# Gated long-convolution layer, then rotary grouped-query attention, with adaptive modulation

A Trainium2 kernel in Tile, and a series of changes to it. Each change is traced through the code, then its result is given.

The kernel normalizes `x` and `ctxt`, transposes and modulates them into `h_hi`/`h_lo` and `hc_hi`/`hc_lo`, and projects them with matmuls split into a high and a low part. A loop over eight channel groups `g` builds filters in `kfilter`, transforms them in `kdft` and the signal in `fwd`, multiplies the spectra, and stores the gated result to DRAM scratch. After an output projection, the second layer forms keys, values and queries and runs attention over eight head pairs. TensorE does the matmuls and transposes into PSUM, while VectorE, ScalarE and GpSimd split and scale, and the first two evacuate PSUM. Data dependencies between tiles order the engines, and each tag's slots pass on only when the earlier tile's accesses are done.

## The inputs

The reference program's inputs, by name, type and shape:

~~~text
x: float32 [1, 512, 1024]
c: float32 [1, 1024]
ctx: float32 [1, 256, 1024]
c_ctx: float32 [1024]
norm_g: float32 [2, 1024]
ada_w: float32 [2, 1024, 3072]
ada_b: float32 [2, 3072]
hy_w_in: float32 [1, 1024, 8192]
hy_conv_w: float32 [1, 3, 6144]
hy_conv_b: float32 [1, 6144]
hy_fw1: float32 [1, 33, 64]
hy_fb1: float32 [1, 64]
hy_fw2: float32 [1, 64, 64]
hy_fb2: float32 [1, 64]
hy_fw3: float32 [1, 64, 64]
hy_fb3: float32 [1, 64]
hy_fw4: float32 [1, 64, 4096]
hy_freq: float32 [1, 64]
hy_d: float32 [1, 2048]
hy_w_out: float32 [1, 2048, 1024]
at_w_in: float32 [1, 1024, 5120]
at_q_g: float32 [1, 128]
at_k_g: float32 [1, 128]
at_w_out: float32 [1, 2048, 1024]
~~~

## The kernel

This version passes the check below. Parts that the changes do not touch are left out, as marked.

~~~python
import math
from contextlib import ExitStack
import numpy as np
import concourse.bass as bass
import concourse.tile as tile
from concourse import mybir
from concourse._compat import with_exitstack
from concourse.masks import make_identity
F32 = mybir.dt.float32
F32R = mybir.dt.float32r
AF = mybir.ActivationFunctionType
ALU = mybir.AluOpType
AX = mybir.AxisListType
PSUM = bass.MemoryType.PSUM
DRAM = bass.MemoryType.DRAM
P = 128
DM = 1024
KD = DM // P
EH = 2048
NCH = EH // P
LL = 512
LC = 256
T = LL + LC
NH = 16
NKV = 4
HD = 128
EPS = 1e-6
TWO_PI_INV = 1.0 / (2.0 * math.pi)
MAGIC = 1.5 * 2.0 ** 23
def _two_pi_parts():
    a = 2.0 * math.pi
    out = []
    for _ in range(2):
        m, e = math.frexp(a)
        q = math.floor(m * 2 ** 12) / 2 ** 12 * 2.0 ** e
        out.append(q)
        a -= q
    out.append(float(np.float32(a)))
    return out
TP1, TP2, TP3 = _two_pi_parts()
PI_SAFE = float(np.nextafter(np.float32(math.pi), np.float32(0)))
@with_exitstack
def hybrid_kernel(ctx: ExitStack, tc: tile.TileContext, x, c, ctxt, c_ctx, norm_g, ada_w, ada_b,
                  hy_w_in, hy_conv_w, hy_conv_b, fw1, fb1, fw2, fb2, fw3, fb3, fw4, freq, hy_d,
                  hy_w_out, at_w_in, at_q_g, at_k_g, at_w_out,
                  k_fhi, k_flo, k_i, k_khi, k_klo, k_z, k_dec, k_rope, out, dbg=None):
    nc = tc.nc
    V, S, G, TE = nc.vector, nc.scalar, nc.gpsimd, nc.tensor
    dbg = dbg or {}
    def pool(name, bufs=1, space=None, side=None):
        kw = {} if space is None else {"space": space}
        if side:
            kw["side"] = side
        if space is not DRAM:
            kw["reuse_waits"] = "tile"
        return tc.tile_pool(name=name, bufs=bufs, **kw)
    def mm3(ps, lh, ll, rh, rl, first, last):
        TE.matmul(ps, lh, rh, start=first, stop=False)
        TE.matmul(ps, lh, rl, start=False, stop=False)
        TE.matmul(ps, ll, rh, start=False, stop=last)
    def f(ap):
        return ap.bitcast(F32)
    gp = ctx.enter_context(pool("glob"))
    dr = ctx.enter_context(pool("scratch", space=DRAM))
    ident = gp.tile([P, P], F32, tag="ident", name="ident")
    make_identity(nc, ident)
    ones = gp.tile([P, P], F32, tag="ones", name="ones")
    G.memset(ones, 1.0)
    mhalf = gp.tile([P, 8], F32, tag="mhalf", name="mhalf")
    G.memset(mhalf, -0.5)
    h_hi = gp.tile([P, KD, LL], F32R, tag="h_hi", name="h_hi")
    h_lo = gp.tile([P, KD, LL], F32R, tag="h_lo", name="h_lo")
    hc_hi = gp.tile([P, KD, LC], F32R, tag="hc", name="hc_hi", bufs=2)
    hc_lo = gp.tile([P, KD, LC], F32R, tag="hc", name="hc_lo", bufs=2)
    y_scr = dr.tile([NCH, P, T], F32, tag="y_scr", name="y_scr")
    x1_scr = dr.tile([4, P, DM], F32, tag="x1_scr", name="x1_scr")
    g_scr = {k: dr.tile([1, DM], F32, tag=f"g_scr{k}", name=f"g_scr{k}") for k in ("00", "01", "10")}
    n_w = [0]
    lo_default, w_last = [G], [None]
    def after(ins):
        return tc.issue_after(ins.ins if hasattr(ins, "ins") else ins)
    p1 = ctx.enter_context(ExitStack())
    wp, NWB, NST = ctx.enter_context(pool("wpipe")), 2, 3
    NAB, NACC = 2, 2
    def load_w(src, shape, scale_row=None, lo_eng=None, st=None, more=None):
        n_w[0] += 1
        i = n_w[0]
        if st is None:
            st = wp.tile([P, 1024], F32, tag="stg", name=f"stg{i}", bufs=NST)
        if more:
            hi, lo = more(i)
        else:
            hi = wp.tile([P, 1024], F32R, tag="whi", name=f"whi{i}", bufs=NWB)
            lo = wp.tile([P, 1024], F32R, tag="wlo", name=f"wlo{i}", bufs=NWB)
        w_last[0] = nc.sync.dma_start(st.rearrange("p (a b) -> p a b", a=shape[0]), src)
        if scale_row is not None:
            V.tensor_tensor(st, st, scale_row, ALU.mult)
        S.copy(hi, st)
        (lo_eng or lo_default[0]).tensor_tensor(lo, st, f(hi), ALU.subtract)
        return (hi.rearrange("p (a b) -> p a b", a=shape[0]),
                lo.rearrange("p (a b) -> p a b", a=shape[0]))
    NA, NB, NC_ = 80, 128, 80
    vb = gp.tile([P, NA + NB + NC_], F32, tag="vb", name="vb")
# ... lines 104 to 106 left out
    def col_w(tap, tl):
        return vb[:, NA + tap * 48 + tl: NA + tap * 48 + tl + 1]
    def col_b(tl):
        return vb[:, NA + 144 + tl: NA + 145 + tl]
    def col_d(i):
        return vb[:, NA + 192 + i: NA + 193 + i]
    sil = gp.tile([P, 16], F32, tag="sil", name="sil")
    ada = [gp.tile([P, 48], F32, tag=f"ada{l}", name=f"ada{l}") for l in range(2)]
    gsc = [gp.tile([P, 16], F32, tag=f"gsc{l}", name=f"gsc{l}") for l in range(2)]
    rn = gp.tile([P, 32], F32, tag="rn", name="rn")
    def col_sh(l, s, k):
        return ada[l][:, s * 24 + k: s * 24 + k + 1]
    def col_gsc(l, s, k):
        return gsc[l][:, s * 8 + k: s * 8 + k + 1]
# ... lines 121 to 123 left out
    def mmt(name):
        return pm.tile([P, 512], F32, tag="mm", name=name, bufs=4)
    def axt(name):
        return pa.tile([P, 512], F32, tag="ax", name=name, bufs=4)
    def ada_cols(l, o0, width, accs, streams, nm):
        n = width // P
        pt = axt(f"adap{nm}")
        for si, s in enumerate(streams):
            for j in range(n):
                TE.matmul(pt[:, si * n + j: si * n + j + 1], accs[si][:, j * P:(j + 1) * P], ones[:, 0:1],
                          start=True, stop=True)
        for si, s in enumerate(streams):
            V.tensor_tensor(ada[l][:, s * 24 + o0 // P: s * 24 + o0 // P + n], pt[:, si * n:(si + 1) * n],
                            vb[:, 32 + l * 24 + o0 // P: 32 + l * 24 + o0 // P + n], ALU.add)
    def make_gsc(l):
        for s in range(2):
            V.scalar_tensor_tensor(gsc[l][:, s * 8:(s + 1) * 8], ada[l][:, s * 24 + 8: s * 24 + 16], 1.0,
                                   vb[:, l * 8:(l + 1) * 8], ALU.add, ALU.mult)
    def ada_pairs(l, o0, streams, accp):
        nm = f"_{l}_{o0}"
        accs = []
        def step(kk):
            st = wp.tile([P, 1024], F32, tag="stg", name=f"adas{nm}_{kk}", bufs=NST)
# ... lines 147 to 149 left out
            for n_, s in enumerate(streams):
                if kk == 0:
                    accs.append(accp.tile([P, 512], F32, tag="adaacc", name=f"adaacc{nm}_{s}", bufs=NACC))
# ... lines 153 to 158 left out
        def gate_rows():
            st = wp.tile([P, 1024], F32, tag="stg", name=f"adag{nm}", bufs=NST)
            nc.sync.dma_start(st[0:1, 0:512], ada_b[l:l + 1, o0:o0 + 512])
            for n_, s in enumerate(streams):
                pt = axt(f"adag{nm}_{s}")
                TE.matmul(pt[0:1, :], ones[:, 0:1], accs[n_], start=True, stop=True)
                V.tensor_tensor(st[0:1, 512:1024], pt[0:1, :], st[0:1, 0:512], ALU.add)
                nc.sync.dma_start(g_scr[f"{l}{s}"][:, o0 - 2 * DM:o0 - 2 * DM + 512], st[0:1, 512:1024])
        last = gate_rows if o0 >= 2 * DM else lambda: ada_cols(l, o0, 512, accs, streams, nm)
        return [lambda kk=kk: step(kk) for kk in range(4)] + [last]
    def rms_rstd(ss, n, name, npool):
        V.tensor_scalar(ss, ss, 1.0 / DM, EPS, ALU.mult, ALU.add)
        r = npool.tile([P, 8], F32, tag="rstd", name=name, bufs=2)
        G.tensor_tensor(r[:, :n], ss, mhalf[:, :n], ALU.pow)
        return r
    hc_done = []
    def h_write(pt, s, k):
        hi, lo, w, en = (h_hi, h_lo, LL, V) if s == 0 else (hc_hi, hc_lo, LC, G)
        t = cvtile(f"hf_{s}_{k}")
        S.activation(t[:, :w], pt[:, :w], AF.Identity, bias=col_sh(0, s, k), scale=col_gsc(0, s, k))
        if s:
            S.copy(hi[:, k, :], t[:, :w])
        else:
            V.tensor_copy(hi[:, k, :], t[:, :w])
        r = en.tensor_tensor(lo[:, k, :], t[:, :w], f(hi[:, k, :]), ALU.subtract)
        if s:
            hc_done.append(r)
# ... lines 186 to 189 left out
    def ytile(name):
        return hp.tile([P, 512], F32, tag="Y", name=name, bufs=6)
    def abtile(name):
        return hp.tile([P, 1024], F32, tag="AB", name=name, bufs=NAB)
    def cvtile(name):
        return hp.tile([P, T], F32, tag="cv", name=name, bufs=5)
    rows = wp.tile([P, 1024], F32, tag="stg", name="rows", bufs=NST)
# ... lines 197 to 201 left out
    zt = f(wp.tile([P, 1024], F32R, tag="wlo", name="zt", bufs=NWB))[0:33, 0:T]
# ... lines 203 to 221 left out
    for li, w in enumerate((w1, w2, w3)):
        m = P if li == 2 else 64
        a = f(wp.tile([P, 1024], F32R, tag="whi", name=f"ma{li}", bufs=NWB))[:, 0:T]
        n = f(wp.tile([P, 1024], F32R, tag="wlo", name=f"mn{li}", bufs=NWB))[:, 0:T]
# ... lines 226 to 236 left out
        cur, kdim = a, 64
    if "h3" in dbg:
        nc.sync.dma_start(dbg["h3"], cur)
    h3 = k0.tile([P, T], F32R, tag="h3", name="h3")
    h3t = wp.tile([P, 1024], F32R, tag="wlo", name="h3t", bufs=NWB)[:, 0:T]
    V.tensor_copy(h3t, cur)
    V.tensor_copy(h3[0:64], f(h3t[0:64]))
    V.tensor_tensor(h3[64:128], cur[64:128], f(h3t[64:128]), ALU.subtract)
    halves = [ytile(f"x{i}") for i in range(6)]
    ux = [f(hp.tile([P, 6, 256], F32R, tag=t, name=f"x{t}")) for t in ("uth", "utl")]
    halves += [u_[:, 2 * i:2 * i + 2, :].rearrange("p a b -> p (a b)") for u_ in ux for i in range(3)]
    ss = kg.tile([P, 12], F32, tag="ss", name="ss")
    sq = kg.tile([P, 512], F32, tag="ko", name="sq", bufs=2)
    def load_x(i):
        t, c_ = i // 2, slice(i % 2 * 512, i % 2 * 512 + 512)
        nc.sync.dma_start(halves[i], x[0, t * P:(t + 1) * P, c_] if t < 4 else ctxt[0, (t - 4) * P:(t - 3) * P, c_])
        S.activation(sq, halves[i], AF.Square, accum_out=ss[:, i:i + 1])
    ptr = axt("ptr2")
    TE.transpose(ptr[:, 0:NB], rowsB, ident)
    TE.transpose(ptr[:, NB:NB + NC_], rowsC[0:NC_], ident[0:NC_, 0:NC_])
    V.tensor_copy(vb[:, NA:], ptr[:, 0:NB + NC_])
    prow = [mmt(f"prow{i}") for i in range(4)]
    for k in range(KD):
        if k >= 4:
            for i in range(3):
                load_x((k - 4) * 3 + i)
        for half in range(2):
            if half:
                st = wp.tile([P, 1024], F32, tag="stg", name=f"ad{k}_{half}", bufs=NST)
            else:
                st = abtile(f"ad{k}_{half}")
            nc.sync.dma_start(st, ada_w[0][k * P:(k + 1) * P, half * DM:(half + 1) * DM])
            for i in range(2):
                TE.matmul(prow[half * 2 + i][0:2, :], silv[:, k, :], st[:, i * 512:(i + 1) * 512],
                          start=k == 0, stop=k == KD - 1)
    sv = ss.rearrange("p (t i) -> p t i", i=2)
    V.tensor_tensor(sv[:, :, 0], sv[:, :, 0], sv[:, :, 1], ALU.add)
    r0 = rms_rstd(sv[:, :, 0], 6, "r0", kg)
    for i in range(12):
        V.tensor_scalar(halves[i], halves[i], r0[:, i // 2:i // 2 + 1], None, ALU.mult)
    first_w = {e: load_w(hy_w_in[0][:, e * P:(e + 1) * P].rearrange("(k p) e -> p k e", p=P), (KD, P), lo_eng=V,
                         more=None if e == 16 else lambda i: [hp.tile([P, 1024], F32R, tag="AB", name=f"fw{x}", bufs=NAB)
                                                              for x in range(2)])
               for e in (16, 32)}
    padc = axt("padc")
    for i in range(4):
        srow = cvtile(f"srow{i}")
        (S.copy if i % 2 else V.tensor_copy)(srow[0:2, 0:512], prow[i][0:2, :])
        for j in range(4):
            o = (i * 4 + j) * 2
            TE.matmul(padc[:, o:o + 2], srow[0:2, j * P:(j + 1) * P], ident[0:2, 0:2], start=True, stop=True)
    pv = padc[:, 0:32].rearrange("p (k s) -> p s k", s=2)
    for s in range(2):
        V.tensor_tensor(ada[0][:, s * 24:s * 24 + 16], pv[:, s, :], vb[:, 32:48], ALU.add)
    make_gsc(0)
    fw4v = fw4[0].rearrange("a (s c) -> a s c", s=2)
    kfs, kts = {}, {}
    def kfilter(g):
        c_ = slice(g * 256, (g + 1) * 256)
        ws = wp.tile([P, 1024], F32, tag="stg", name=f"w4s{g}", bufs=NST)[:, 0:512]
        for hh in range(2):
            nc.sync.dma_start(ws[hh * 64:hh * 64 + 64].rearrange("p (s c) -> p s c", s=2), fw4v[:, :, c_])
        wh = k0.tile([P, 512], F32R, tag="w4h", name=f"w4h{g}")
        wl = k0.tile([P, 512], F32R, tag="w4l", name=f"w4l{g}")
        S.copy(wh, ws)
        G.tensor_tensor(wl, ws, f(wh), ALU.subtract)
        kl = kg.tile([P, 4, 512], F32, tag="kfl", name=f"kfl{g}")
        kc = kg.tile([P, 2, 512], F32, tag="kfc", name=f"kfc{g}")
        kfs[g] = (kl, kc)
        def lags(tl):
            dc = k0.tile([P, 256], F32, tag="dec", name=f"dec{g}_{tl}", bufs=2)
            nc.sync.dma_start(dc, k_dec[tl][:, c_])
            pk = axt(f"pk{g}_{tl}")
            hs = h3[:, tl * P:(tl + 1) * P]
            TE.matmul(pk, hs, wh, start=True, stop=False)
            TE.matmul(pk, hs, wl, start=False, stop=True)
            dst = kl[:, tl, :] if tl < 4 else kc[:, tl - 4, :]
            V.tensor_tensor(dst.rearrange("p (a b) -> p a b", a=2), pk.rearrange("p (a b) -> p a b", a=2),
                            dc.unsqueeze(1).broadcast_to([P, 2, 256]), ALU.mult)
            if tl in (2, 4):
                V.memset(dst[0:1, 256:512], 0.0)
        return [lambda tl=tl: lags(tl) for tl in range(6)]
    def knorm(g):
        kl, kc = kfs[g]
        mxs = []
        for si, src in ((0, kl), (1, kc)):
            mx = kg.tile([P, 256], F32, tag="mx", name=f"mx{g}_{si}", bufs=2)
# ... lines 324 to 326 left out
        def finish():
            pn = axt(f"pn{g}")
            for si in range(2):
                for j in range(2):
                    TE.matmul(pn[:, si * 2 + j:si * 2 + j + 1], mxs[si][:, j * P:(j + 1) * P], ones[:, 0:1],
                              start=True, stop=True)
            for si in range(2):
                r = rn[:, si * 16 + 2 * g:si * 16 + 2 * g + 2]
                V.tensor_scalar(r, pn[:, si * 2:si * 2 + 2], 256.0, None, ALU.mult)
                V.reciprocal(r, r)
        return finish
    def kdft(g, nm, mset):
        kl, kc = kfs[g]
        hf, hb = slice(0, 256), slice(256, 512)
        banks = []
        for par in range(2):
            F = kg.tile([P, 512], F32, tag="F", name=f"F{g}{nm}{par}")
            if nm == "p":
                a, b = kl[:, par, hf], kl[:, 2 + par, hf]
                c0, c1, d0, d1 = a, b, a, b
            elif nm == "m":
                a, b = kl[:, par, hb], kl[:, 2 + par, hb]
                c0, c1, d0, d1 = a, b, b, a
            else:
                src = kl[:, 2 + par, :] if nm == "0" else kc[:, par, :]
                c0, c1, d0, d1 = src[:, hf], src[:, hb], src[:, hf], src[:, hb]
            G.tensor_tensor(F[:, 0:256], c0, c1, ALU.add)
            G.tensor_tensor(F[:, 256:512], d0, d1, ALU.subtract)
            if nm == "p" and par == 0:
                G.tensor_copy(F[0:1, 0:256], kl[0:1, 0, hf])
            Fh = kg.tile([P, 512], F32R, tag="Fh", name=f"Fh{g}{nm}{par}", bufs=2)
            Fl = kg.tile([P, 512], F32R, tag="Fl", name=f"Fl{g}{nm}{par}", bufs=2)
            S.copy(Fh, F)
            G.tensor_tensor(Fl, F, f(Fh), ALU.subtract)
            banks.append((Fh, Fl))
        def finish():
            pts = []
            for par in range(2):
                pt = axt(f"ks{g}{nm}{par}")
                for cs in range(2):
                    r_ = slice(cs * 256, (cs + 1) * 256)
                    Fh, Fl = banks[par]
                    mm3(pt[:, r_], kmat[0][:, mset, par, cs, :], kmat[1][:, mset, par, cs, :],
                        Fh[:, r_], Fl[:, r_], True, True)
                pts.append(pt)
            o = kg.tile([P, 512], F32, tag="ko", name=f"ko{g}{nm}", bufs=2)
            S.copy(o, pts[1])
            for jt, op in enumerate((ALU.add, ALU.subtract)):
                t = kg.tile([P, 512], F32, tag="kt", name=f"kt{g}{nm}{jt}", bufs=8)
                V.tensor_tensor(t, pts[0], o, op)
                kts[g, nm, jt] = t
        return finish
    KSETS = (("m", 0), ("p", 0), ("0", 1), ("c", 1))
    hy_w = hy_w_in[0]
    def in_step(w, pl, pc, k):
        (hi, lo), fi, la = w, k == 0, k == KD - 1
        TE.matmul(pl, hi[:, k, :], h_hi[:, k, :], start=fi, stop=False)
        TE.matmul(pl, hi[:, k, :], h_lo[:, k, :], start=False, stop=False)
        TE.matmul(pc[:, 0:LC], hi[:, k, :], hc_hi[:, k, :], start=fi, stop=False)
        TE.matmul(pc[:, 0:LC], hi[:, k, :], hc_lo[:, k, :], start=False, stop=False)
        TE.matmul(pl, lo[:, k, :], h_hi[:, k, :], start=False, stop=la)
        TE.matmul(pc[:, 0:LC], lo[:, k, :], hc_hi[:, k, :], start=False, stop=la)
    def spread(items, k, n=KD):
        for it in items[k * len(items) // n:(k + 1) * len(items) // n]:
            it()
    begun = {}
    def begin(es, items):
        ws = [first_w[e] for e in es]
        for e in es:
            begun[e] = mmt(f"pl_{e}"), mmt(f"pc_{e}")
        AHEAD = 2
        for k in range(KD + AHEAD):
            for s in range(2 if k < KD else 0):
                pt = axt(f"xT{k}_{s}")
                for t in range(4 if s == 0 else 2):
                    src = halves[(t + 4 * s) * 2 + k // 4][:, (k % 4) * P:(k % 4 + 1) * P]
                    TE.transpose(pt[:, t * P:(t + 1) * P], src, ident)
                h_write(pt, s, k)
            for e, w in zip(es, ws):
                if k >= AHEAD:
                    in_step(w, *begun[e], k - AHEAD)
            spread(items, k, KD + AHEAD)
    def in_proj(e, name, items):
        if e in begun:
            return begun.pop(e)
        w = load_w(hy_w[:, e * P:(e + 1) * P].rearrange("(k p) e -> p k e", p=P), (KD, P),
                   lo_eng=V if e == 0 else None)
        pl, pc = mmt(f"pl{name}"), mmt(f"pc{name}")
        for k in range(KD):
            in_step(w, pl, pc, k)
            spread(items, k)
        return pl, pc
    def conv(tl, name, items):
        pl, pc = in_proj(tl, name, items)
        o = cvtile(f"cv{name}")
        for pt, lo_, n in ((pl, 0, LL), (pc, LL, LC)):
            S.activation(o[:, lo_:lo_ + n], pt[:, 0:n], AF.Identity, bias=col_b(tl), scale=col_w(1, tl))
            V.scalar_tensor_tensor(o[:, lo_ + 1:lo_ + n], pt[:, 0:n - 1], col_w(0, tl),
                                   o[:, lo_ + 1:lo_ + n], ALU.mult, ALU.add)
            V.scalar_tensor_tensor(o[:, lo_:lo_ + n - 1], pt[:, 1:n], col_w(2, tl),
                                   o[:, lo_:lo_ + n - 1], ALU.mult, ALU.add)
        return o
    us, uts, gxs, szs0 = {}, {}, {}, {}
    def u_stage(g, j, it0, it1):
# ... lines 431 to 435 left out
        fd = hp.tile([P, 3, 2, P], F32, tag="upm", name=f"upm{i}")
        uv = u.rearrange("p (b t) -> p b t", b=3)
        V.tensor_tensor(fd[:, :, 0, :], uv[:, :, 128:256], uv[:, :, 127::-1], ALU.add)
        V.tensor_tensor(fd[:, :, 1, :], uv[:, :, 128:256], uv[:, :, 127::-1], ALU.subtract)
        if j == 0:
            uts[g] = [hp.tile([P, 6, 256], F32R, tag=t, name=f"{t}{g}") for t in ("uth", "utl")]
        uth, utl = uts[g]
        def turned(b, n):
            pt = axt(f"ut{i}_{b}")
            for q in range(n):
                TE.transpose(pt[:, q * P:(q + 1) * P], fd[:, (b + q) // 2, (b + q) % 2, :], ident)
            pv = pt[:, 0:n * P].rearrange("p (a b) -> p a b", a=n)
            dh = uth[:, b:b + n, j * P:(j + 1) * P]
            S.copy(dh, pv)
            V.tensor_tensor(utl[:, b:b + n, j * P:(j + 1) * P], pv, f(dh), ALU.subtract)
        return [lambda: turned(0, 4), lambda: turned(4, 2)]
    def fwd(g, b, jt):
        uth, utl = uts[g]
        pu = axt(f"pu{g}_{b}_{jt}")
        for cs in range(2):
            c_ = slice(jt * P, (jt + 1) * P)
            mm3(pu[:, cs * 256:(cs + 1) * 256], kfwd[0][:, cs, c_], kfwd[1][:, cs, c_],
                uth[:, 2 * b + cs, :], utl[:, 2 * b + cs, :], True, True)
        return pu
    def times(pu, kt, name):
        t = abtile(name)
        V.tensor_tensor(t.rearrange("p (x y c) -> p x y c", x=2, y=2),
                        pu.rearrange("p (y c) -> p y c", y=2).unsqueeze(1).broadcast_to([P, 2, 2, 256]),
                        kt.rearrange("p (x c) -> p x c", x=2).unsqueeze(2).broadcast_to([P, 2, 2, 256]), ALU.mult)
        return t
    def combine(t, jt, name):
        y = ytile(name)
        o1, o2 = (ALU.subtract, ALU.add) if jt == 0 else (ALU.add, ALU.subtract)
        V.tensor_tensor(y[:, 0:256], t[:, 0:256], t[:, 768:1024], o1)
        V.tensor_tensor(y[:, 256:512], t[:, 256:512], t[:, 512:768], o2)
        return y
# ... lines 472 to 474 left out
        def transform(b):
            pus[b] = fwd(g, b, jt)
        def product(o, ka, kb):
            a = times(pus[0], kts[g, ka, jt], f"ab{g}{jt}{o}a")
            b = times(pus[1], kts[g, kb, jt], f"ab{g}{jt}{o}b")
            V.tensor_tensor(a, a, b, ALU.add)
            ysp[g, o, jt] = combine(a, jt, f"Y{g}_{o}_{jt}")
        def product_ctx():
            a = times(pus[2], kts[g, "c", jt], f"ab{g}{jt}c")
            ysp[g, 2, jt] = combine(a, jt, f"Y{g}_2_{jt}")
        return [lambda: transform(0), lambda: transform(1), lambda: product(0, "0", "m"), lambda: transform(2),
                lambda: product(1, "p", "0"), product_ctx]
    def z_stage(g, j, items):
        i = 2 * g + j
        pl, pc = in_proj(48 + i, f"z_{i}", items)
        sz = hp.tile([P, T], F32, tag="sz", name=f"sz{i}")
        S.activation(sz[:, 0:LL], pl, AF.Silu)
        S.activation(sz[:, LL:T], pc[:, 0:LC], AF.Silu)
        szs0[i] = sz
    def x0_stage(g, j, items):
        i = 2 * g + j
        x0 = conv(i, f"x0_{i}", items)
        V.tensor_tensor(x0, x0, szs0.pop(i), ALU.mult)
        gxs[i] = x0
    def y_stage(g, j):
# ... lines 500 to 507 left out
        y = hp.tile([P, T], F32, tag="y", name=f"y{i}") if i < NCH - 1 else cvtile(f"y{i}")
        yv = y.rearrange("p (b t) -> p b t", b=3)
        for bk, b0, nb in ((0, 0, 2), (1, 2, 1)):
            r = rn[:, bk * 16 + i:bk * 16 + i + 1]
            pv = banks[bk][:, 0:nb * 256].rearrange("p (b s t) -> p b s t", b=nb, s=2)
            qs = hp.tile([P, 2, P], F32, tag="qs", name=f"qs{i}_{bk}")
# ... lines 514 to 524 left out
    def ada_next():
        if todo:
            todo.pop(0)()
    def later(fn, *a):
        box = []
        return [lambda: box.append(fn(*a)), lambda: box[0]()]
    def filter_items(g):
        if g >= 8:
            return []
        lags = []
        return [lambda: lags.extend(kfilter(g))] + [lambda i=i: lags[i]() for i in range(6)]
    def run(items):
        for it in items:
            it()
    begin((16, 32), filter_items(0))
    kmat = []
    for i, src in enumerate((k_khi, k_klo)):
        kmat.append(k0.tile([P, 2, 2, 2, P], F32R, tag=f"kmat{i}", name=f"kmat{i}"))
        with after(hc_done[2]):
            G.dma_start(kmat[i], src.rearrange("p (a b c d) -> p a b c d", a=2, b=2, c=2))
    kinv = kg.tile([P, 2, 2, P], F32, tag="kinv", name="kinv")
    nc.sync.dma_start(kinv, k_i.rearrange("p (a b c) -> p a b c", a=2, b=2))
    kfwd = []
    for i, src in enumerate((k_fhi, k_flo)):
        t = k0.tile([P, 2, 256], F32R, tag=f"kfwd{i}", name=f"kfwd{i}")
        with after(hc_done[2]):
            G.dma_start(t, src.rearrange("p (a b) -> p a b", a=2))
        kfwd.append(t)
    none = lambda: None
    steps = (("m - y - - - - -", "- - Mp - Y - - -", "- - Po - - a - -", "- n Oc - N - - -", "- a C - a - - -"),
             ("- - - - - - - -", "- - - - - - - -", "nm - - - Mp - - -", "N Po - - - Oc - -", "- - - C - a - -"))
    for g in range(8):
        ks = [later(kdft, g, *k) for k in KSETS]
        kn = later(knorm, g)
        ya = [lambda: y_stage(g - 1, 0)] if g else []
        yb = [lambda: y_stage(g - 1, 1)] if g else []
        def slots(text):
            table = {"n": kn[0], "N": kn[1], "a": ada_next, "-": none, "y": lambda: [y() for y in ya],
                     "Y": lambda: [y() for y in yb]}
            for i in range(4):
                table["mpoc"[i]], table["MPOC"[i]] = ks[i]
            return [lambda w=w: [table[ch]() for ch in w] for w in text.split()]
# ... lines 567 to 581 left out
    def more_w(i):
        return tuple(wp2.tile([P, 1024], F32R, tag=t, name=f"{t}{i}", bufs=2) for t in ("whx", "wlx"))
    h_hi1 = gp.tile([P, KD, LL], F32R, tag="h_hi", name="h_hi1")
    h_lo1 = gp.tile([P, KD, LL], F32R, tag="h_lo", name="h_lo1")
    hc_hi1 = gp.tile([P, KD, LC], F32R, tag="hc", name="hc_hi1", bufs=2)
    hc_lo1 = gp.tile([P, KD, LC], F32R, tag="hc", name="hc_lo1", bufs=2)
    NG = 6
    gates, xr, xn, ssl = [], [], [], []
    def hf_tile(name):
        return o2.tile([P, 512], F32, tag="hf", name=name, bufs=3)
    ys, wts, banks = {}, {}, {}
    def out_mm(g, half, cht):
        yh, yl = ys[half, cht]
        wh, wl = wts[half, cht // 2]
        t_ = slice(LL + g * P, LL + (g + 1) * P) if g < 2 else slice((g - 2) * P, (g - 1) * P)
        mm3(banks[half][g], yh[:, t_], yl[:, t_], wh[:, cht % 2, :], wl[:, cht % 2, :], cht == 0, cht == NCH - 1)
    def early_tiles(cht):
        yf = (kg.tile([P, 2, 512], F32, tag="kfc", name=f"yf0_{cht}").rearrange("p a b -> p (a b)")[:, 0:T] if cht == 1 else
              hp.tile([P, 3, 2, P], F32, tag="upm", name=f"yf0_{cht}").rearrange("p a b c -> p (a b c)"))
        if cht == 0:
            t = kg.tile([P, 2, 1024], F32R, tag="kfl", name="yhl0")
            return yf, t[:, 0, 0:T], t[:, 1, 0:T]
        t = hp.tile([P, 6, 256], F32R, tag=("uth", "utl")[cht - 1], name=f"yhl{cht}")
        return yf, *(t[:, 3 * i:3 * i + 3, :].rearrange("p a b -> p (a b)") for i in range(2))
    def row_tiles(half, cht):
        return (o2.tile([P, T], F32, tag="yf", name=f"yf{half}_{cht}", bufs=3),
                *(o2.tile([P, T], F32R, tag=f"y{x}", name=f"y{x}{half}_{cht}", bufs=5) for x in "hl"))
    def out_prepare(half, cht):
        c_ = slice(half * 512, (half + 1) * 512)
        if cht == 0:
            banks[half] = [(axt if g < 2 else mmt)(f"po{half}_{g}") for g in range(NG)]
        if cht % 2 == 0:
            wts[half, cht // 2] = load_w(hy_w_out[0][cht * P:(cht + 2) * P, c_].rearrange("(a p) d -> p a d", p=P),
                                         (2, 512), lo_eng=G if (half, cht) < (0, 6) else V,
                                         more=more_w if cht // 2 % 2 else None)
# ... lines 617 to 621 left out
    def out_part(half, chts, tail, extra):
        for cht in chts:
            out_prepare(half, cht)
            if cht < NCH - tail:
                for g in range(NG):
                    out_mm(g, half, cht)
            if cht in extra:
                extra[cht]()
    def out_finish(g, half, tail):
# ... lines 631 to 635 left out
        sq = o2.tile([P, 512], F32, tag="sq", name=f"sq{half}_{g}")
# ... lines 637 to 644 left out
    def turn_rows(g, ks):
        s = 1 if g < 2 else 0
        hi, lo = (hc_hi1, hc_lo1) if s else (h_hi1, h_lo1)
        d = slice((g - 2 + 2 * s) * P, (g + 2 * s) * P)
        for k in ks:
            pt = axt(f"x1T{g}_{k}")
            for t in range(2):
                TE.transpose(pt[:, t * P:(t + 1) * P], xn[g + t][k // 4][:, (k % 4) * P:(k % 4 + 1) * P], ident)
            t = hf_tile(f"hf1_{g}_{k}")
            S.activation(t[:, 0:2 * P], pt[:, 0:2 * P], AF.Identity, bias=col_sh(1, s, k), scale=col_gsc(1, s, k))
            V.tensor_copy(hi[:, k, d], t[:, 0:2 * P])
            V.tensor_tensor(lo[:, k, d], t[:, 0:2 * P], f(hi[:, k, d]), ALU.subtract)
    aw = at_w_in[0]
    w_seq = {}
    def load_half(key, c0, hf, more, lo_eng=None):
        w_seq[key, hf] = load_w(aw[hf * 512:(hf + 1) * 512, c0:c0 + 256].rearrange("(k p) e -> p k e", p=P), (4, 256),
                                None, lo_eng, None, more)
    t_scr = {x: dr.tile([P, 1024], F32, tag=f"t_scr{x}", name=f"t_scr{x}") for x in "qk"}
    tks = []
    def tables(gvec, nm):
        rope = wp.tile([P, 1024], F32, tag="stg", name=f"rope{nm}", bufs=NST)
        nc.sync.dma_start(rope.rearrange("p (a t d) -> p a t d", a=2, t=4), k_rope)
        if not tks:
            tks.append(o2.tile([P, 1024 + HD], F32, tag="tbk", name="tbk"))
# ... lines 669 to 681 left out
    def load_rows():
        ssl.append(o2.tile([P, 2 * NG], F32, tag="ssl", name="ssl"))
        for s in (1, 0):
            t = o2.tile([P, DM], F32, tag=f"gate{s}", name=f"gate0{s}")
            nc.sync.dma_start(t, g_scr[f"0{s}"].broadcast_to([P, DM]))
            gates.append(t)
        for g in range(NG):
            xr.append([o2.tile([P, 512], F32, tag=f"xr{g}_{half}", name=f"xr{g}_{half}") for half in range(2)])
            xn.append(xr[g] if g < 2 else [o2.tile([P, 512], F32, tag=f"xn{g}_{half}", name=f"xn{g}_{half}")
# ... lines 691 to 695 left out
    TA, TB, EARLY = 2, 4, 3
# ... lines 697 to 710 left out
    place = {"A": lambda n: o2.tile([P, 256], F32, tag="rA", name=n, bufs=2),
             "B": lambda n: o2.tile([P, 256], F32, tag="rB", name=n, bufs=2),
             "kst": lambda n: o2.tile([P, 512], F32R, tag="kst", name=n, bufs=3),
             "junk": lambda n: o2.tile([P, HD], F32, tag="junk", name=n),
             "mm": mmt, "tr": axt}
    def qk_norm(pt, tab, t, name):
        gb, tcos, tsin = tab
        junk = place["junk"](f"jk{name}")
        s2 = gp.tile([P, 2], F32, tag="s2", name=f"s2{name}", bufs=3)
# ... lines 720 to 722 left out
        r = gp.tile([P, 2], F32, tag="r2", name=f"r2{name}", bufs=3)
        pool_last[0] = G.tensor_tensor(r, s2, mhalf[:, 0:2], ALU.pow)
        A = place["A"](f"rA{name}")
# ... lines 726 to 730 left out
        B = place["B"](f"rB{name}")
# ... lines 732 to 743 left out
    def proj_half(key, t, hf):
# ... lines 745 to 756 left out
        return pt
    def two_heads_T(src, name):
        tp_ = place["tr"](name)
        for hd in range(2):
            TE.transpose(tp_[:, hd * P:(hd + 1) * P], src[:, hd * P:(hd + 1) * P], ident)
        return tp_[:, 0:256].rearrange("p (a b) -> p a b", a=2)
    kv_scr = [dr.tile([2, P, 4 * T], F32, tag=f"kv_scr{i}", name=f"kv_scr{i}") for i in range(2)]
    def kv_out(pv, ck, base, t, name):
        st = place["kst"](name).rearrange("p (h s c) -> p h s c", h=2, s=2)
        S.copy(st[:, :, 0, :], pv)
        V.tensor_tensor(st[:, :, 1, :], pv, f(st[:, :, 0, :]), ALU.subtract)
        for hd in range(2):
            dst = kv_scr[ck][hd][:, base:base + 2 * T].rearrange("p (s t) -> p s t", s=2)
            nc.sync.dma_start(dst[:, :, t * P:(t + 1) * P], f(st[:, hd]))
    kn_, pool_last = {}, [None]
    def k_piece(ck, t, hf):
        pt = proj_half(f"k{ck}", t, hf)
        if hf:
            kn_[ck, t] = qk_norm(pt, tabk, t if t < 4 else None, f"k{ck}_{t}")
    def kt_piece(ck, t):
        kv_out(two_heads_T(kn_.pop((ck, t)), f"ktp{ck}_{t}"), ck, 0, t, f"kst{ck}_{t}")
    def v_piece(ck, t, hf):
        pt = proj_half(f"v{ck}", t, hf)
        if hf:
            kv_out(pt[:, 0:256].rearrange("p (a b) -> p a b", a=2), ck, 2 * T, t, f"vst{ck}_{t}")
    def load_q(p, hf, lo_eng=None):
        load_half(f"q{p}", p * 256, hf, more_w if hf else None, lo_eng)
    def whole(fn, *a):
        for hf in range(2):
            fn(*a, hf)
# ... lines 787 to 824 left out
    def m3(name):
        return pm3.tile([P, 512], F32, tag="m3", name=name, bufs=4)
    def s3(name):
        return pm3.tile([P, 1024], F32, tag="s3", name=name, bufs=2)
    at = ctx.enter_context(pool("attn"))
    place.update({"A": lambda n: at.tile([P, 256], F32, tag="rA", name=n, bufs=3),
                  "B": lambda n: at.tile([P, 256], F32, tag="rB", name=n, bufs=2),
                  "kst": lambda n: at.tile([P, 512], F32R, tag="kst", name=n, bufs=2),
                  "junk": lambda n: at.tile([P, HD], F32, tag="junk", name=n),
# ... lines 834 to 836 left out
    tq = at.tile([P, 2, 4, HD], F32, tag="tb", name="tbq")
    nc.scalar.dma_start(tq, t_scr["q"].rearrange("p (a t d) -> p a t d", a=2, t=4))
    tabq = None, tq[:, 0], tq[:, 1]
    tk = at.tile([P, 2, 4, HD], F32, tag="x1_3", name="tbk")
    gbk = at.tile([P, HD], F32, tag="gate1", name="gbk")
# ... lines 842 to 844 left out
    def q_piece(p, t, hf):
        pt = proj_half(f"q{p}", t, hf)
        if hf:
            qn_[p, t] = qk_norm(pt, tabq, t, f"q{p}_{t}")
    def qt_piece(p, t):
        if t == 0:
            qhl[p] = [at.tile([P, 2, LL], F32R, tag=f"q{x}", name=f"q{x}{p}", bufs=2) for x in "hl"]
        tv = two_heads_T(qn_.pop((p, t)), f"qtp{p}_{t}")
        dh = qhl[p][0][:, :, t * P:(t + 1) * P]
        S.copy(dh, tv)
        V.tensor_tensor(qhl[p][1][:, :, t * P:(t + 1) * P], tv, f(dh), ALU.subtract)
    def load_z(p, hd, lo_eng=None):
        e = EH + 1024 + (p * 2 + hd) * HD
        wz[p * 2 + hd] = load_w(aw[:, e:e + P].rearrange("(k p) e -> p k e", p=P), (KD, P),
                                lo_eng=lo_eng, more=more_w if hd else None)
    def z_piece(p, hd, i):
        head = p * 2 + hd
        if i == 0:
            pz_[head] = m3(f"pz{head}")
        zh, zl = wz[head]
        for k in range(i * 2, i * 2 + 2):
            mm3(pz_[head], zh[:, k, :], zl[:, k, :], h_hi1[:, k, :], h_lo1[:, k, :], k == 0, k == KD - 1)
        if i == 3:
            sz = szs[head] = at.tile([P, LL], F32, tag="sz3", name=f"sz3_{head}", bufs=3)
            S.activation(sz, pz_[head], AF.Tanh, scale=0.5)
            V.scalar_tensor_tensor(sz, sz, 1.0, pz_.pop(head), ALU.add, ALU.mult)
    def load_o(p, hd, lo_eng=None):
        wo[p, hd] = load_w(at_w_out[0][(p * 2 + hd) * P:(p * 2 + hd + 1) * P, :].unsqueeze(1), (1, DM),
                           grow1 if p == NP - 1 else None, lo_eng, more=more_w if hd else None)
# ... lines 874 to 891 left out
    def load_res():
        xres.append(f(gp.tile([P, KD, LL], F32R, tag="h_hi", name="xres"))
                    .rearrange("p (t a) c -> p t (a c)", t=4))
        for t in range(4):
            nc.sync.dma_start(xres[0][:, t, :], x1_scr[t])
    scale = HD ** -0.5
    NP = NH // 2
    xres = []
    wz, wo, qhl, qn_, pz_, szs, ohl, kvt, es, pts = ({} for _ in range(10))
    def load_kv(kv):
        kvt[kv] = at.tile([P, 4, T], F32R, tag="kvt", name=f"kvt{kv}", bufs=2)
        with after(pool_last[0]):
            G.dma_start(kvt[kv], kv_scr[kv // 2][kv % 2].rearrange("p (s t) -> p s t", s=4))
    def score(n):
# ... lines 906 to 913 left out
        st = at.tile([P, 4], F32, tag="st", name=f"st{n}", bufs=4)
        V.tensor_reduce(st[:, 0:1], sc[:, 0:T], AX.X, ALU.max)
        V.tensor_scalar(st[:, 1:2], st[:, 0:1], -scale, None, ALU.mult)
        E = at.tile([P, T], F32, tag="E", name=f"E{n}", bufs=2)
# ... lines 918 to 921 left out
    def turn(n):
        if n % 2 == 0:
            pts[n // 2] = [at.tile([P, 6, 256], F32R, tag=f"pt{x}", name=f"pt{x}{n}", bufs=2) for x in "hl"]
        E = es.pop(n)
# ... lines 926 to 933 left out
    def mix(m):
# ... lines 935 to 937 left out
        if m % 4 == 0:
            t = gp.tile([P, KD, LC], F32R, tag="hc", name=f"ohl{p}", bufs=2)
# ... lines 940 to 946 left out
        og = at.tile([P, 256], F32, tag="og", name=f"og{m}", bufs=1)
# ... lines 948 to 971 left out
    PC = 1.28
# ... lines 973 to 976 left out
    for p in range(NP):
        nxt = p + 1 < NP
        fill = []
        def add(cost, fn, *a):
            fill.append((cost, fn, a))
        if p == 1:
            grow1 = at.tile([P, DM], F32, tag="gate1", name="grow1")
            x1 = [at.tile([P, DM], F32, tag=f"x1_{t}", name=f"x1_{t}") for t in range(4)]
# ... lines 985 to 1017 left out
        def run_to(frac):
            while fill and done[0] < frac * total - 1e-6:
                cost, fn, a = fill.pop(0)
                done[0] += cost
                fn(*a)
# ... lines 1023 to 1043 left out
def _trig(num, den):
    a = np.pi * np.mod(num, 2 * den).astype(np.float64) / den
    return [np.cos(a), np.sin(a)]
def _split12(a):
    hi32 = a.astype(np.float32)
    bits = hi32.view(np.uint32).astype(np.uint64)
    bits = ((bits + 0x7FF + ((bits >> 12) & 1)) >> 12) << 12
    hi = bits.astype(np.uint32).view(np.float32)
    return hi, (a - hi.astype(np.float64)).astype(np.float32)
def _constants():
    f32 = np.float32
    r = np.arange(P)
    jc = np.concatenate([r, 255 - r])
    km = np.concatenate(_trig((2 * jc[None] + 1) * (2 * r[:, None] + 1), 1024), 1)
    ki = np.concatenate([t for jt in range(2) for t in
                         _trig((2 * jc[jt * P:(jt + 1) * P, None] + 1) * (2 * r[None] + 1), 1024)], 1)
    near = [np.where(r == 0, 0, 256 - 2 * r), 255 - 2 * r]
    kk = np.concatenate([t for d in (2 * r, 2 * r + 1, *near) for t in
                         _trig((2 * r[None] + 1) * d[:, None], 512)], 1)
    bands = 16
    fr = np.linspace(1e-4, bands - 1, bands).astype(f32)[None]
    deltas = np.abs(np.linspace(math.log(1e-2) / 1.5, math.log(1e-2) / 0.3, EH).astype(f32))[None]
    zs, decs = [], []
    for L, d in ((LL, 256 + 2 * r), (LL, 257 + 2 * r), (LL, near[0]), (LL, near[1]), (LC, near[0]), (LC, near[1])):
        t = np.arange(L, dtype=f32) * (f32(1) / f32(L - 1))
        t[-1] = 1
        w = (f32(2.0 * math.pi) * np.arange(L, dtype=f32)) / f32(L)
        a = (fr * w[d][:, None]).astype(np.float64)
        zs.append(np.concatenate([t[d][:, None], np.cos(a), -np.sin(a)], 1).T)
        decs.append(np.exp((-t[d][:, None] * deltas).astype(np.float64)))
    z = np.ascontiguousarray(np.concatenate(zs, 1).astype(f32))
    dec = np.ascontiguousarray(np.stack(decs, 0).astype(f32))
    inv = f32(1) / np.power(f32(10000.0), np.arange(0, 64, 2, dtype=f32) / f32(64)).astype(f32)
    tok = np.arange(LL)
    row = ((tok // 64).astype(f32)[:, None] * inv[None]).astype(np.float64)
    col = ((tok % 64).astype(f32)[:, None] * inv[None]).astype(np.float64)
    cs = np.concatenate([np.cos(row), np.cos(row), np.cos(col), np.cos(col)], 1)
    sn = np.concatenate([-np.sin(row), np.sin(row), -np.sin(col), np.sin(col)], 1)
    rope = np.stack([cs, sn], 0).reshape(2, 4, P, HD).transpose(2, 0, 1, 3)
    rope = np.ascontiguousarray(rope.astype(f32))
    fhi, flo = _split12(km)
    khi, klo = _split12(kk)
    return {"k_fhi": fhi, "k_flo": flo, "k_i": np.ascontiguousarray(ki.astype(f32)),
            "k_khi": khi, "k_klo": klo, "k_z": z, "k_dec": dec, "k_rope": rope}
_INS = ["x", "c", "ctx", "c_ctx", "norm_g", "ada_w", "ada_b", "hy_w_in", "hy_conv_w", "hy_conv_b",
        "hy_fw1", "hy_fb1", "hy_fw2", "hy_fb2", "hy_fw3", "hy_fb3", "hy_fw4", "hy_freq", "hy_d", "hy_w_out",
        "at_w_in", "at_q_g", "at_k_g", "at_w_out"]
_CONSTS = ["k_fhi", "k_flo", "k_i", "k_khi", "k_klo", "k_z", "k_dec", "k_rope"]
def kernel(**inputs):
    import concourse.bacc as _bacc
    from concourse.bass_utils import run_bass_kernel_spmd as _run
    nc = _bacc.Bacc("TRN2", target_bir_lowering=False, num_devices=1)
    consts = _constants()
    arrays, args = {}, []
    for name in _INS + _CONSTS:
        a = np.ascontiguousarray(inputs[name] if name in inputs else consts[name])
        arrays[f"in_{name}_dram"] = a
        args.append(nc.dram_tensor(f"in_{name}_dram", a.shape, mybir.dt.from_np(a.dtype),
                                   kind="ExternalInput").ap())
    out = nc.dram_tensor("out_0_dram", (1, LL, DM), F32, kind="ExternalOutput").ap()
    with tile.TileContext(nc) as tc:
        hybrid_kernel(tc, *args, out)
    r = _run(nc, [arrays], core_ids=[0])
    return r.results[0]["out_0_dram"]
~~~

## The check

Each version is built for the chip and then run in the instruction-level simulator with its race detector on. The run must end, and the outputs must be finite and agree with the reference within bounds. A version can fail by a data race (a PSUM bank conflict among them), a semaphore race, a deadlock, NaN or inf, wrong values, a read of memory that it has not written, or a refusal by the build. The simulator fills memory that was never written with NaN and refuses most reads of bytes that still belong to an earlier tile. Tile gives a tile its slot at its first write; tiles of one tag take their slots in the order in which the code first writes them, while other ready work may be reordered; a deadlock over slots is found when the kernel is built.

## Change 1, to the kernel above

~~~diff
--- before.py
+++ after.py
@@ -43,7 +43,7 @@
 def hybrid_kernel(ctx: ExitStack, tc: tile.TileContext, x, c, ctxt, c_ctx, norm_g, ada_w, ada_b,
                   hy_w_in, hy_conv_w, hy_conv_b, fw1, fb1, fw2, fb2, fw3, fb3, fw4, freq, hy_d,
                   hy_w_out, at_w_in, at_q_g, at_k_g, at_w_out,
-                  k_fhi, k_flo, k_i, k_khi, k_klo, k_z, k_dec, k_rope, out, dbg=None):
+                  k_f, k_i, k_k, k_z, k_dec, k_rope, out, dbg=None):
     nc = tc.nc
     V, S, G, TE = nc.vector, nc.scalar, nc.gpsimd, nc.tensor
     dbg = dbg or {}
@@ -354,20 +354,14 @@
             G.tensor_tensor(F[:, 256:512], d0, d1, ALU.subtract)
             if nm == "p" and par == 0:
                 G.tensor_copy(F[0:1, 0:256], kl[0:1, 0, hf])
-            Fh = kg.tile([P, 512], F32R, tag="Fh", name=f"Fh{g}{nm}{par}", bufs=2)
-            Fl = kg.tile([P, 512], F32R, tag="Fl", name=f"Fl{g}{nm}{par}", bufs=2)
-            S.copy(Fh, F)
-            G.tensor_tensor(Fl, F, f(Fh), ALU.subtract)
-            banks.append((Fh, Fl))
+            banks.append(F)
         def finish():
             pts = []
             for par in range(2):
                 pt = axt(f"ks{g}{nm}{par}")
                 for cs in range(2):
                     r_ = slice(cs * 256, (cs + 1) * 256)
-                    Fh, Fl = banks[par]
-                    mm3(pt[:, r_], kmat[0][:, mset, par, cs, :], kmat[1][:, mset, par, cs, :],
-                        Fh[:, r_], Fl[:, r_], True, True)
+                    TE.matmul(pt[:, r_], kmat[:, mset, par, cs, :], banks[par][:, r_], start=True, stop=True)
                 pts.append(pt)
             o = kg.tile([P, 512], F32, tag="ko", name=f"ko{g}{nm}", bufs=2)
             S.copy(o, pts[1])
@@ -438,24 +432,21 @@
         V.tensor_tensor(fd[:, :, 0, :], uv[:, :, 128:256], uv[:, :, 127::-1], ALU.add)
         V.tensor_tensor(fd[:, :, 1, :], uv[:, :, 128:256], uv[:, :, 127::-1], ALU.subtract)
         if j == 0:
-            uts[g] = [hp.tile([P, 6, 256], F32R, tag=t, name=f"{t}{g}") for t in ("uth", "utl")]
-        uth, utl = uts[g]
+            uts[g] = hp.tile([P, 6, 256], F32, tag="ut", name=f"ut{g}", bufs=2)
+        ut = uts[g]
         def turned(b, n):
             pt = axt(f"ut{i}_{b}")
             for q in range(n):
                 TE.transpose(pt[:, q * P:(q + 1) * P], fd[:, (b + q) // 2, (b + q) % 2, :], ident)
             pv = pt[:, 0:n * P].rearrange("p (a b) -> p a b", a=n)
-            dh = uth[:, b:b + n, j * P:(j + 1) * P]
-            S.copy(dh, pv)
-            V.tensor_tensor(utl[:, b:b + n, j * P:(j + 1) * P], pv, f(dh), ALU.subtract)
+            S.copy(ut[:, b:b + n, j * P:(j + 1) * P], pv)
         return [lambda: turned(0, 4), lambda: turned(4, 2)]
     def fwd(g, b, jt):
-        uth, utl = uts[g]
+        ut = uts[g]
         pu = axt(f"pu{g}_{b}_{jt}")
         for cs in range(2):
             c_ = slice(jt * P, (jt + 1) * P)
-            mm3(pu[:, cs * 256:(cs + 1) * 256], kfwd[0][:, cs, c_], kfwd[1][:, cs, c_],
-                uth[:, 2 * b + cs, :], utl[:, 2 * b + cs, :], True, True)
+            TE.matmul(pu[:, cs * 256:(cs + 1) * 256], kfwd[:, cs, c_], ut[:, 2 * b + cs, :], start=True, stop=True)
         return pu
     def times(pu, kt, name):
         t = abtile(name)
@@ -537,19 +528,14 @@
         for it in items:
             it()
     begin((16, 32), filter_items(0))
-    kmat = []
-    for i, src in enumerate((k_khi, k_klo)):
-        kmat.append(k0.tile([P, 2, 2, 2, P], F32R, tag=f"kmat{i}", name=f"kmat{i}"))
-        with after(hc_done[2]):
-            G.dma_start(kmat[i], src.rearrange("p (a b c d) -> p a b c d", a=2, b=2, c=2))
+    kmat = k0.tile([P, 2, 2, 2, P], F32, tag="kmat", name="kmat")
+    kfwd = k0.tile([P, 2, 256], F32, tag="kfwd", name="kfwd")
+    with after(hc_done[2]):
+        G.dma_start(kmat, k_k.rearrange("p (a b c d) -> p a b c d", a=2, b=2, c=2))
     kinv = kg.tile([P, 2, 2, P], F32, tag="kinv", name="kinv")
     nc.sync.dma_start(kinv, k_i.rearrange("p (a b c) -> p a b c", a=2, b=2))
-    kfwd = []
-    for i, src in enumerate((k_fhi, k_flo)):
-        t = k0.tile([P, 2, 256], F32R, tag=f"kfwd{i}", name=f"kfwd{i}")
-        with after(hc_done[2]):
-            G.dma_start(t, src.rearrange("p (a b) -> p a b", a=2))
-        kfwd.append(t)
+    with after(hc_done[2]):
+        G.dma_start(kfwd, k_f.rearrange("p (a b) -> p a b", a=2))
     none = lambda: None
     steps = (("m - y - - - - -", "- - Mp - Y - - -", "- - Po - - a - -", "- n Oc - N - - -", "- a C - a - - -"),
              ("- - - - - - - -", "- - - - - - - -", "nm - - - Mp - - -", "N Po - - - Oc - -", "- - - C - a - -"))
@@ -601,7 +587,7 @@
         if cht == 0:
             t = kg.tile([P, 2, 1024], F32R, tag="kfl", name="yhl0")
             return yf, t[:, 0, 0:T], t[:, 1, 0:T]
-        t = hp.tile([P, 6, 256], F32R, tag=("uth", "utl")[cht - 1], name=f"yhl{cht}")
+        t = hp.tile([P, 6, 256], F32R, tag="ut", name=f"yhl{cht}", bufs=2)
         return yf, *(t[:, 3 * i:3 * i + 3, :].rearrange("p a b -> p (a b)") for i in range(2))
     def row_tiles(half, cht):
         return (o2.tile([P, T], F32, tag="yf", name=f"yf{half}_{cht}", bufs=3),
@@ -1044,12 +1030,6 @@
 def _trig(num, den):
     a = np.pi * np.mod(num, 2 * den).astype(np.float64) / den
     return [np.cos(a), np.sin(a)]
-def _split12(a):
-    hi32 = a.astype(np.float32)
-    bits = hi32.view(np.uint32).astype(np.uint64)
-    bits = ((bits + 0x7FF + ((bits >> 12) & 1)) >> 12) << 12
-    hi = bits.astype(np.uint32).view(np.float32)
-    return hi, (a - hi.astype(np.float64)).astype(np.float32)
 def _constants():
     f32 = np.float32
     r = np.arange(P)
@@ -1081,14 +1061,12 @@
     sn = np.concatenate([-np.sin(row), np.sin(row), -np.sin(col), np.sin(col)], 1)
     rope = np.stack([cs, sn], 0).reshape(2, 4, P, HD).transpose(2, 0, 1, 3)
     rope = np.ascontiguousarray(rope.astype(f32))
-    fhi, flo = _split12(km)
-    khi, klo = _split12(kk)
-    return {"k_fhi": fhi, "k_flo": flo, "k_i": np.ascontiguousarray(ki.astype(f32)),
-            "k_khi": khi, "k_klo": klo, "k_z": z, "k_dec": dec, "k_rope": rope}
+    return {"k_f": np.ascontiguousarray(km.astype(f32)), "k_i": np.ascontiguousarray(ki.astype(f32)),
+            "k_k": np.ascontiguousarray(kk.astype(f32)), "k_z": z, "k_dec": dec, "k_rope": rope}
 _INS = ["x", "c", "ctx", "c_ctx", "norm_g", "ada_w", "ada_b", "hy_w_in", "hy_conv_w", "hy_conv_b",
         "hy_fw1", "hy_fb1", "hy_fw2", "hy_fb2", "hy_fw3", "hy_fb3", "hy_fw4", "hy_freq", "hy_d", "hy_w_out",
         "at_w_in", "at_q_g", "at_k_g", "at_w_out"]
-_CONSTS = ["k_fhi", "k_flo", "k_i", "k_khi", "k_klo", "k_z", "k_dec", "k_rope"]
+_CONSTS = ["k_f", "k_i", "k_k", "k_z", "k_dec", "k_rope"]
 def kernel(**inputs):
     import concourse.bacc as _bacc
     from concourse.bass_utils import run_bass_kernel_spmd as _run
~~~

The change replaces the split high/low operands of `kdft` and `fwd` with single F32 tiles `F`, `ut`, `kmat` and `kfwd`, each product becoming one matmul. Two things are to be checked: whether both `F` tiles that `finish` reads can get their turn in the slots of tag "F", and whether tag "ut" fits in SBUF beside the "uth" and "utl" tiles of `ux`.

The loop over `par` in `kdft` writes two `F` tiles on `G` and appends both to `banks`; `finish`, later in the code, reads them. Tag "F" names no `bufs`, so take the tightest count, one slot. The second `F` then waits for the first, whose last readers are the two matmuls of `par` 0. Those need `kmat`, `banks[0]` and their own `pt`, and nothing of `banks[1]`. The sequence is write, two matmuls, write, two matmuls. `pts[0]` and `pts[1]` are neighbours in tag "ax", which has four slots. In `steps`, "Mp", "Po" and "Oc" put each finish before the next start, so no third `F` comes between. The waits form a line.

`ux` keeps "uth" and "utl" at 6 KiB per partition each, and "ut" adds 2 × 6 = 12 KiB. "Fh" and "Fl" give back 4 KiB each, one `kmat` table 4 and one `kfwd` table 2, in all 14 KiB. `k0`, `kg` and `hp`, all in use in the loop over `g`, together need 2 KiB less than in the kernel above.

Verdict: it passes the check.

Result: the version passed the check.

## Change 2, on top of change 1

~~~diff
--- before.py
+++ after.py
@@ -243,7 +243,7 @@
     V.tensor_copy(h3[0:64], f(h3t[0:64]))
     V.tensor_tensor(h3[64:128], cur[64:128], f(h3t[64:128]), ALU.subtract)
     halves = [ytile(f"x{i}") for i in range(6)]
-    ux = [f(hp.tile([P, 6, 256], F32R, tag=t, name=f"x{t}")) for t in ("uth", "utl")]
+    ux = [hp.tile([P, 6, 256], F32, tag="ut", name=f"xut{i}", bufs=2) for i in range(2)]
     halves += [u_[:, 2 * i:2 * i + 2, :].rearrange("p a b -> p (a b)") for u_ in ux for i in range(3)]
     ss = kg.tile([P, 12], F32, tag="ss", name="ss")
     sq = kg.tile([P, 512], F32, tag="ko", name="sq", bufs=2)
@@ -340,7 +340,7 @@
         hf, hb = slice(0, 256), slice(256, 512)
         banks = []
         for par in range(2):
-            F = kg.tile([P, 512], F32, tag="F", name=f"F{g}{nm}{par}")
+            F = kg.tile([P, 512], F32, tag="F", name=f"F{g}{nm}{par}", bufs=4)
             if nm == "p":
                 a, b = kl[:, par, hf], kl[:, 2 + par, hf]
                 c0, c1, d0, d1 = a, b, a, b
~~~

The change moves the two `ux` staging tiles to tag "ut" with two slots and gives tag "F" four slots. Two things are to be checked: whether every read of `halves` in `begin` precedes the first write of the `ut` tile that takes its slot, and whether four "F" slots hold each `F` until the matmuls of its `finish` have read it.

`halves[6]` to `halves[11]` are views of the two `xut` tiles, three in each, and these are the first two tiles of tag "ut". `begin` reads index `(t + 4 * s) * 2 + k // 4`, which covers 0 to 7 for `s` 0 and 8 to 11 for `s` 1, the last at `k` = 7. The call `begin((16, 32), filter_items(0))` stands before the loop over `g`, where `turned` first writes `ut0`, the third tile of the tag. That write waits for the transposes of `xut0`, and no transpose needs a `uts` tile. Every user of the tag gives `bufs=2` and 6 KiB.

Each set of `kdft` writes two `F` tiles, so four slots hold two sets. Set "0" brings the fifth and sixth tiles, which take the slots of set "m". `steps` places "M" before "p" and "P" before "o", so the matmuls of "M" precede those writes, and they need only `kmat`, their own `F` tiles and `pt`. At most three extra slots add at most 6 KiB to `kg`, while `hp` drops the 12 KiB of "uth" and "utl".

Verdict: it passes the check.

Result: the version passed the check.

## Change 3, on top of change 2

~~~diff
--- before.py
+++ after.py
@@ -255,40 +255,71 @@
     TE.transpose(ptr[:, 0:NB], rowsB, ident)
     TE.transpose(ptr[:, NB:NB + NC_], rowsC[0:NC_], ident[0:NC_, 0:NC_])
     V.tensor_copy(vb[:, NA:], ptr[:, 0:NB + NC_])
-    prow = [mmt(f"prow{i}") for i in range(4)]
+    silp = kg.tile([P, KD, 32], F32, tag="silp", name="silp")
+    G.memset(silp, 0.0)
+    V.tensor_copy(silp[:, :, 0:2], silv)
+    sel = kg.tile([P, 2, 2], F32, tag="sel", name="sel")
+    iv = ident.rearrange("p (y x r) -> p y x r", y=2, x=2)
+    V.tensor_tensor(sel, iv[:, 0, :, 0:2], iv[:, 1, :, 0:2], ALU.add)
+    prow = {}
+    ad_st = {}
+    def ada0_load(dh, k):
+        c_ = slice(dh * 512, dh * 512 + 512)
+        src = ada_w[0][k * P:(k + 1) * P, 0:2 * DM].rearrange("p (x o) -> p x o", x=2)[:, :, c_]
+        if dh and k >= 4:
+            if k % 2 == 0:
+                ad_st["big"] = (k0.tile([P, 4, 512], F32, tag="kmat", name=f"ad{dh}_{k}") if k == 4 else
+                                kg.tile([P, 4, 512], F32, tag="kfl", name=f"ad{dh}_{k}"))
+            t = ad_st["big"][:, k % 2 * 2:k % 2 * 2 + 2, :]
+            nc.sync.dma_start(t, src)
+            ad_st[dh, k] = [t[:, 0, :], t[:, 1, :]]
+        elif dh == 0 and k % 2 == 0:
+            t = abtile(f"ad{dh}_{k}").rearrange("p (x o) -> p x o", x=2)
+            nc.sync.dma_start(t, src)
+            ad_st[dh, k] = [t[:, 0, :], t[:, 1, :]]
+        else:
+            ad_st[dh, k] = [kg.tile([P, 512], F32, tag="kt", name=f"ad{dh}_{k}_{x_}", bufs=8) for x_ in range(2)]
+            for x_ in range(2):
+                nc.sync.dma_start(ad_st[dh, k][x_], src[:, x_, :])
+    def ada0(dh, k, behind=None):
+        if k == 0:
+            prow[dh] = (axt if dh else mmt)(f"prow{dh}")
+        for x_, t in enumerate(ad_st.pop((dh, k))):
+            q = (k % 2 * 2 + x_) * 32
+            with after(behind) if behind else ExitStack():
+                TE.matmul(prow[dh][q:q + 32, :], silp[:, k, :], t, start=k < 2, stop=k >= KD - 2)
+    def ada0_cols(dh):
+        srow = cvtile(f"srow{dh}")
+        S.copy(srow[:, 0:512], prow[dh])
+        padc = axt(f"padc{dh}")
+        for j in range(4):
+            TE.matmul(padc[:, j * 4:j * 4 + 4], srow[:, j * P:(j + 1) * P], sel.rearrange("p x s -> p (x s)"),
+                      start=True, stop=True)
+        pv = padc[:, 0:16].rearrange("p (j x s) -> p s x j", x=2, s=2)
+        bv = vb[:, 32:48].rearrange("p (x k) -> p x k", x=2)[:, :, dh * 4:dh * 4 + 4]
+        for s in range(2):
+            av = ada[0][:, s * 24:s * 24 + 16].rearrange("p (x k) -> p x k", x=2)[:, :, dh * 4:dh * 4 + 4]
+            V.tensor_tensor(av, pv[:, s], bv, ALU.add)
+            V.scalar_tensor_tensor(gsc[0][:, s * 8 + dh * 4:s * 8 + dh * 4 + 4], av[:, 1, :], 1.0,
+                                   vb[:, dh * 4:dh * 4 + 4], ALU.add, ALU.mult)
     for k in range(KD):
-        if k >= 4:
-            for i in range(3):
-                load_x((k - 4) * 3 + i)
-        for half in range(2):
-            if half:
-                st = wp.tile([P, 1024], F32, tag="stg", name=f"ad{k}_{half}", bufs=NST)
-            else:
-                st = abtile(f"ad{k}_{half}")
-            nc.sync.dma_start(st, ada_w[0][k * P:(k + 1) * P, half * DM:(half + 1) * DM])
-            for i in range(2):
-                TE.matmul(prow[half * 2 + i][0:2, :], silv[:, k, :], st[:, i * 512:(i + 1) * 512],
-                          start=k == 0, stop=k == KD - 1)
+        if k == 4:
+            for i in range(12):
+                load_x(i)
+        ada0_load(0, k)
+        ada0(0, k)
+    first_w = {e: load_w(hy_w_in[0][:, e * P:(e + 1) * P].rearrange("(k p) e -> p k e", p=P), (KD, P), lo_eng=V,
+                         more=None if e == 16 else lambda i: [hp.tile([P, 1024], F32R, tag="AB", name=f"fw{x}", bufs=NAB)
+                                                              for x in range(2)])
+               for e in (16, 32)}
+    for k in range(KD):
+        ada0_load(1, k)
     sv = ss.rearrange("p (t i) -> p t i", i=2)
     V.tensor_tensor(sv[:, :, 0], sv[:, :, 0], sv[:, :, 1], ALU.add)
     r0 = rms_rstd(sv[:, :, 0], 6, "r0", kg)
     for i in range(12):
         V.tensor_scalar(halves[i], halves[i], r0[:, i // 2:i // 2 + 1], None, ALU.mult)
-    first_w = {e: load_w(hy_w_in[0][:, e * P:(e + 1) * P].rearrange("(k p) e -> p k e", p=P), (KD, P), lo_eng=V,
-                         more=None if e == 16 else lambda i: [hp.tile([P, 1024], F32R, tag="AB", name=f"fw{x}", bufs=NAB)
-                                                              for x in range(2)])
-               for e in (16, 32)}
-    padc = axt("padc")
-    for i in range(4):
-        srow = cvtile(f"srow{i}")
-        (S.copy if i % 2 else V.tensor_copy)(srow[0:2, 0:512], prow[i][0:2, :])
-        for j in range(4):
-            o = (i * 4 + j) * 2
-            TE.matmul(padc[:, o:o + 2], srow[0:2, j * P:(j + 1) * P], ident[0:2, 0:2], start=True, stop=True)
-    pv = padc[:, 0:32].rearrange("p (k s) -> p s k", s=2)
-    for s in range(2):
-        V.tensor_tensor(ada[0][:, s * 24:s * 24 + 16], pv[:, s, :], vb[:, 32:48], ALU.add)
-    make_gsc(0)
+    ada0_cols(0)
     fw4v = fw4[0].rearrange("a (s c) -> a s c", s=2)
     kfs, kts = {}, {}
     def kfilter(g):
~~~

The change splits layer 0's shift and scale computation into `ada0_load`, `ada0` and `ada0_cols` over two column halves, with `prow` accumulated in four partition quadrants. Two things are to be checked: whether the `start` flags in `ada0` let each quadrant of `prow` accumulate exactly its own products, and whether every column of `ada[0]` and `gsc[0]` that `h_write` reads has been written.

`ada0` writes at `q = (k % 2 * 2 + x_) * 32`: even `k` at partitions 0 and 32, odd `k` at 64 and 96. `start=k < 2` is therefore true once per quadrant, and each quadrant collects four products. By the Trainium skill's page "PSUM — Partial Sum Buffer", such a flag clears only the quadrants its matmul writes. The accumulation holds, and the 32 columns of `silp` fill every partition that `S.copy` reads.

`ada0_cols(dh)` writes only the slice `dh * 4:dh * 4 + 4` of each eight columns. The diff calls it once, as `ada0_cols(0)`, in place of the code that added all 16 columns and called `make_gsc(0)`. `ada0_load(1, k)` loads the other half of the weights, but `ada0(1, k)` and `ada0_cols(1)` are never called.

`begin` still calls `h_write` for `k` 0 to 7. At `k` = 4, `s` = 0, the activation in `h_write` takes `col_sh(0, 0, 4)`, which is `ada[0][:, 4:5]`, as its bias. No write to it precedes. The same activation's scale, column 4 of `gsc[0]`, is missing for the same reason; the bias alone makes it a read of unwritten memory.

Verdict: it reads memory that it has not written, or goes out of bounds.

Result: the version read memory that it had not written, or went out of bounds.

~~~text
RuntimeError: Attempt to read data for sbuf tensor ada0_83 (id: 15) accessed memory that's uninitialized
~~~
